# A change to a kernel

A Trainium2 kernel in Tile for eight cores. Each change is traced through the code before it is run; then its result is given, and at the end why.

## The reference

~~~python
import math
import jax, jax.numpy as jnp
from jax import lax
import numpy as np
D_MODEL = 2048
BATCH = 1
SEQ = 512
DEPTH = 1
MIX_WIDTH = D_MODEL
ATTN_WIDTH = MIX_WIDTH // 2
CONV_WIDTH = MIX_WIDTH - ATTN_WIDTH
N_HEADS = 8
HEAD_DIM = ATTN_WIDTH // N_HEADS
QK_DIM = HEAD_DIM // 2
CONV_K = 3
D_FF = ((8 * D_MODEL + 3 * 256 - 1) // (3 * 256)) * 256
N_BUCKETS = 32
MAX_DISTANCE = 128
Q_BLOCK = 128
NORM_EPS = 1e-6
SUBLN_EPS = 1e-5
IN_COLS = 3 * ATTN_WIDTH + 3 * CONV_WIDTH
kernel_name = "hybrid_diffattn_shortconv_sandwich"
def rms_norm(x, g, eps=NORM_EPS):
    xf = x.astype(jnp.float32)
    y = xf * lax.rsqrt(jnp.mean(xf * xf, axis=-1, keepdims=True) + eps)
    return (y * g.astype(jnp.float32)).astype(x.dtype)
def rel_bucket(dist):
    n = jnp.maximum(dist, 0)
    max_exact = N_BUCKETS // 2
    nf = jnp.maximum(n, max_exact).astype(jnp.float32)
    large = max_exact + (jnp.log(nf / max_exact) / math.log(MAX_DISTANCE / max_exact)
                         * (N_BUCKETS - max_exact)).astype(jnp.int32)
    large = jnp.minimum(large, N_BUCKETS - 1)
    return jnp.where(n < max_exact, n, large)
def diff_attention(q, k, v, lam, rel_bias):
    b, s = q.shape[0], q.shape[1]
    nb = s // Q_BLOCK
    scale = QK_DIM ** -0.5
    k_pos = jnp.arange(s, dtype=jnp.int32)
    q_blocks = q.reshape(b, nb, Q_BLOCK, N_HEADS, 2, QK_DIM).transpose(1, 0, 2, 3, 4, 5)
    starts = jnp.arange(nb, dtype=jnp.int32) * Q_BLOCK
    def block(args):
        q_blk, start = args
        q_pos = start + jnp.arange(Q_BLOCK, dtype=jnp.int32)
        dist = q_pos[:, None] - k_pos[None, :]
        bias = jnp.transpose(rel_bias[rel_bucket(dist)], (2, 0, 1)).astype(jnp.float32)
        logits = jnp.einsum('bqhcd,bkhcd->bhcqk', q_blk, k).astype(jnp.float32) * scale
        logits = logits + bias[None, :, None]
        logits = jnp.where(dist >= 0, logits, -jnp.inf)
        p = jax.nn.softmax(logits, axis=-1)
        w = (p[:, :, 0] - lam * p[:, :, 1]).astype(v.dtype)
        return jnp.einsum('bhqk,bkhe->bqhe', w, v)
    o = lax.map(block, (q_blocks, starts))
    return o.transpose(1, 0, 2, 3, 4).reshape(b, s, N_HEADS, HEAD_DIM)
def short_conv(h, w):
    return lax.conv_general_dilated(
        h, w[:, None, :].astype(h.dtype), window_strides=(1,),
        padding=[(CONV_K - 1, 0)], dimension_numbers=('NWC', 'WIO', 'NWC'),
        feature_group_count=h.shape[-1])
def setup_float32(seed: int = 0) -> dict:
    key = jax.random.key(0)
    ks = jax.random.split(key, 20)
    f32 = jnp.float32
    nrm = lambda k, shape, s: jax.random.normal(k, shape, f32) * s
    gain = lambda k, shape: 1.0 + 0.05 * jax.random.normal(k, shape, f32)
    return {
        "x": jax.random.normal(ks[0], (BATCH, SEQ, D_MODEL), f32),
        "w_in": nrm(ks[1], (DEPTH, D_MODEL, IN_COLS), D_MODEL ** -0.5),
        "w_out": nrm(ks[2], (DEPTH, MIX_WIDTH, D_MODEL), MIX_WIDTH ** -0.5),
        "lambda_q1": nrm(ks[3], (DEPTH, QK_DIM), 0.1),
        "lambda_k1": nrm(ks[4], (DEPTH, QK_DIM), 0.1),
        "lambda_q2": nrm(ks[5], (DEPTH, QK_DIM), 0.1),
        "lambda_k2": nrm(ks[6], (DEPTH, QK_DIM), 0.1),
        "subln_gain": gain(ks[7], (DEPTH, HEAD_DIM)),
        "conv_w": nrm(ks[8], (DEPTH, CONV_K, CONV_WIDTH), CONV_K ** -0.5),
        "conv_norm_gain": gain(ks[9], (DEPTH, CONV_WIDTH)),
        "rel_bias": nrm(ks[10], (N_BUCKETS, N_HEADS), 0.5),
        "w_gate": nrm(ks[11], (DEPTH, D_MODEL, D_FF), D_MODEL ** -0.5),
        "w_up": nrm(ks[12], (DEPTH, D_MODEL, D_FF), D_MODEL ** -0.5),
        "w_down": nrm(ks[13], (DEPTH, D_FF, D_MODEL), D_FF ** -0.5),
        "norm_mix_pre": gain(ks[14], (DEPTH, D_MODEL)),
        "norm_mix_post": gain(ks[15], (DEPTH, D_MODEL)),
        "norm_ffn_pre": gain(ks[16], (DEPTH, D_MODEL)),
        "norm_ffn_post": gain(ks[17], (DEPTH, D_MODEL)),
    }
def reference_float32(x, w_in, w_out, lambda_q1, lambda_k1, lambda_q2, lambda_k2, subln_gain,
              conv_w, conv_norm_gain, rel_bias, w_gate, w_up, w_down,
              norm_mix_pre, norm_mix_post, norm_ffn_pre, norm_ffn_post):
    b, s, _ = x.shape
    A, C = ATTN_WIDTH, CONV_WIDTH
    split_at = [A, 2 * A, 3 * A, 3 * A + C, 3 * A + 2 * C]
    for l in range(DEPTH):
        lambda_init = 0.8 - 0.6 * math.exp(-0.3 * l)
        hn = rms_norm(x, norm_mix_pre[l])
        proj = hn @ w_in[l]
        q, k, v, gate_b, gate_c, hc = jnp.split(proj, split_at, axis=-1)
        q = q.reshape(b, s, N_HEADS, 2, QK_DIM)
        k = k.reshape(b, s, N_HEADS, 2, QK_DIM)
        v = v.reshape(b, s, N_HEADS, HEAD_DIM)
        lam = (jnp.exp(jnp.sum(lambda_q1[l].astype(jnp.float32) * lambda_k1[l].astype(jnp.float32)))
               - jnp.exp(jnp.sum(lambda_q2[l].astype(jnp.float32) * lambda_k2[l].astype(jnp.float32)))
               + lambda_init)
        a = diff_attention(q, k, v, lam, rel_bias)
        a = rms_norm(a, subln_gain[l], SUBLN_EPS) * (1.0 - lambda_init)
        a = a.reshape(b, s, A)
        c = gate_b * short_conv(gate_c * hc, conv_w[l])
        c = rms_norm(c, conv_norm_gain[l])
        mix = jnp.concatenate([a, c], axis=-1) @ w_out[l]
        x = x + rms_norm(mix, norm_mix_post[l])
        hn = rms_norm(x, norm_ffn_pre[l])
        f = (jax.nn.silu(hn @ w_gate[l]) * (hn @ w_up[l])) @ w_down[l]
        x = x + rms_norm(f, norm_ffn_post[l])
    return x
_drawn_inputs = setup_float32
def setup_float32(seed=0):
    import zlib
    import numpy as np
    out = dict(_drawn_inputs(seed))
    spreads = {}
    factors = {'lambda_q1': 3.938, 'lambda_k1': 2.858, 'lambda_q2': 8.0}
    for name, (base, spread) in spreads.items():
        noise = np.random.default_rng([zlib.crc32(name.encode()), seed]).standard_normal(out[name].shape)
        drawn = base * np.exp(spread * noise) if base else spread * noise
        out[name] = __import__('jax').numpy.asarray(drawn.astype(out[name].dtype))
    for name, factor in factors.items():
        out[name] = (out[name] * factor).astype(out[name].dtype)
    return out
def setup_inputs():
    return {k: jnp.asarray(v).astype(jnp.bfloat16) for k, v in setup_float32(0).items()}
def reference(**inputs):
    out = reference_float32(**{k: v.astype(jnp.float32) for k, v in inputs.items()})
    return jax.tree.map(lambda v: v.astype(jnp.bfloat16), out)
~~~

## The kernel

This version passes the check below. Parts that the changes do not touch are left out, as marked.

~~~python
import math
import numpy as np
import ml_dtypes
import concourse.bass as bass
from concourse import mybir
BF = mybir.dt.bfloat16
F32 = mybir.dt.float32
ALU = mybir.AluOpType
ACT = mybir.ActivationFunctionType
AX = mybir.AxisListType
SYNC = mybir.DependencyInfo(mybir.DependencyClass.Sync, mybir.DependencyReason.DATA)
GROUPS = [list(range(8))]
ALL = ("core_a", "core_b", "hbm")
D = 2048
S = 512
P = 128
KT = D // P
# ... lines 18 to 25 left out
        "conv_norm_gain": (None, ALL),
    }
def _bucket(n):
    n = max(n, 0)
    if n < 16:
        return n
    v = np.float32(np.log(np.float32(n) / np.float32(16.0))) / np.float32(math.log(8.0)) * np.float32(16.0)
    return min(16 + int(v), 31)
def kernel(tc, ins, outs):
    nc = tc.nc
    out = outs[0]
    ident_np = np.eye(P, dtype=np.float32)
    anti_np = ident_np[::-1].copy()
    sel_np = np.zeros((P, 2, 32), np.float32)
    for r in range(8):
# ... lines 41 to 47 stand in the diff
            if i % 16 == j % 16:
                bsel_np[i, j] = 1.0
    oh_np = np.zeros((33, 384), np.float32)
    for m in range(384):
        dist = 255 - m
        if dist >= 0:
# ... lines 54 to 78 stand in the diff
            if len(chain) >= depth:
                tc.add_manual_dep(d.ins, chain[-depth].ins.name, SYNC, reason="bound the loads in flight")
            chain.append(d)
        def gain(nm):
            g = cp.tile([P, 256], BF, name="g_" + nm)
# ... lines 84 to 108 stand in the diff
        nc.vector.memset(rb[:], NEG)
        nc.gpsimd.dma_start(out=rb[0:32, :], in_=ins["rel_bias"][:, bass.ds(gpid, 1)])
        lamt = cp.tile([P, 4, 64], BF, name="lamt")
        for i, nm in enumerate(("lambda_q1", "lambda_k1", "lambda_q2", "lambda_k2")):
            nc.gpsimd.dma_start(out=lamt[:, i, :], in_=ins[nm].broadcast_to([P, 64]))
        cw = cp.tile([P, 3], BF, name="cw")
        nc.gpsimd.dma_start(out=cw[:], in_=ins["conv_w"][0].rearrange("k c -> c k"))
        cg = cp.tile([P, 1], BF, name="cg")
# ... lines 117 to 125 stand in the diff
            nc.sync.dma_start(out=xt[:, t, :], in_=src.rearrange("a (q f) -> q a f", q=8))
        bsel = cp.tile([P, P], F32, name="bsel")
        nc.sync.dma_start(out=bsel[:], in_=bsel_d[:])
        wo = cp.tile([P, 2, D], BF, name="wo")
        for i in range(2):
            wload(wo[:, i, :], w_out[0, bass.ds(spid * 128 + 1024 * i, 128), :])
        g_mix_post = gain("norm_mix_post")
        g_ffn_pre = gain("norm_ffn_pre")
        g_ffn_post = gain("norm_ffn_post")
        wg = cp.tile([P, KT, FF], BF, name="wg")
        wu = cp.tile([P, KT, FF], BF, name="wu")
        for c0, c1 in ((0, 256), (256, 512), (512, 704)):
            for k0 in range(0, KT, 8):
# ... lines 139 to 144 stand in the diff
        eps6 = cp.tile([P, 1], F32, name="eps6")
# ... lines 146 to 153 stand in the diff
            r = wk.tile([P, w], F32, name=name + "rs", bufs=2)
            nc.scalar.activation(r[:], ln[:], ACT.Exp, scale=-0.5)
            return r
        def rstd_pow(ssq, n, eps, name="r"):
            ms = wk.tile([P, 1], F32, name=name + "ms", bufs=2)
            nc.vector.tensor_scalar(ms[:], ssq, 1.0 / n, eps, op0=ALU.mult, op1=ALU.add)
            r = wk.tile([P, 1], F32, name=name + "rs", bufs=2)
            nc.gpsimd.tensor_tensor(r[:], ms[:], nhalf[:], op=ALU.pow)
            return r
        def row_ssq(src, name):
            junk = wk.tile([P, 256], BF, name="junk", bufs=2)
            ss = wk.tile([P, 1], F32, name=name + "ss", bufs=2)
            nc.scalar.activation(junk[:], src, ACT.Square, accum_out=ss[:])
            pb = bank(name + "pb")
            nc.tensor.matmul(pb[:, 0:1], lhsT=bsel[:], rhs=ss[:], start=True, stop=True)
            return pb[:, 0:1]
        def send(cc, sem, dst, src, **pat):
# ... lines 171 to 186 stand in the diff
                for s in range(4):
                    q = 2 * s + h
                    nc.tensor.matmul(po[32 * s:32 * s + 32, 0:256], lhsT=sel[:, h * 32:(h + 1) * 32],
# ... lines 190 to 255 stand in the diff
        v = cp.tile([P, 4, P], BF, name="v")
        u = cp.tile([P, 2 + S], F32, name="u")
        nc.vector.memset(u[:, 0:2], 0.0)
        aT = cp.tile([P, 4, P], BF, name="aT")
        cT = cp.tile([P, 4, P], BF, name="cT")
        class Plan:
            def __init__(self):
                self.now, self.side, self.n = 0.0, [], 0
            def add(self, gen, delay=0.0):
                self.side.append([self.now + delay, self.n, gen])
                self.n += 1
            def step(self, e):
                before = self.now
                try:
                    d = next(e[2])
                    if callable(d):
                        e[0] = d
                    else:
                        e[0] = self.now + d
                except StopIteration:
                    self.side.remove(e)
            def ready(self, e):
                return e[0]() if callable(e[0]) else e[0] <= self.now
            def run_ready(self):
                while True:
# ... lines 281 to 284 left out
            def dense(self, fn, cost):
                self.run_ready()
                fn()
                self.now += cost
            def until(self, cond):
                self.run_ready()
                while not cond():
                    times = [e[0] for e in self.side if not callable(e[0])]
                    assert times, "nothing left to wait for"
                    self.now = max(self.now, min(times))
                    self.run_ready()
        plan = Plan()
        done = {}
        def has(*keys):
            return lambda: all(done.get(k, 1e9) <= plan.now for k in keys)
        def mark(key, delay=0.0):
            done[key] = plan.now + delay
        def wake(delay):
            def g():
                yield delay
            plan.add(g())
        COL = 1 / 1950.0
# ... lines 307 to 325 stand in the diff
                for i in range(nt):
                    nc.tensor.transpose(pt[:, i * P:(i + 1) * P], vT[:, i * P:(i + 1) * P], ident)
# ... lines 328 to 356 stand in the diff
                yield 1.3
                pss = bank("pss")
                nc.tensor.matmul(pss[0:1, 0:n], lhsT=ones[:, 0:1], rhs=c2[:, 0:n], start=True, stop=True)
                css = wk.tile([1, 256], F32, name="css", bufs=2)
                nc.scalar.copy(css[:, 0:n], pss[0:1, 0:n])
# ... lines 362 to 368 stand in the diff
                yield 2.0
            plan.add(task())
        def attention(t):
            yield has(("qkv", t // 2))
            nk = (t + 1) * P
            qs = slice(t * P, (t + 1) * P)
            lo = max(t - 1, 0) * P
            bw = nk - lo
            s_ = [bank("s0"), bank("s1")]
            for c in range(2):
                cs = slice(64 * c, 64 * c + 64)
                nc.tensor.matmul(s_[c][:, 0:nk], lhsT=qT[cs, qs], rhs=kT[cs, 0:nk], start=True, stop=False, skip_group_check=True)
            for c in range(2):
                nc.tensor.matmul(s_[c][:, lo:nk], lhsT=anti, rhs=hank[:, 256 - bw:256], start=False, stop=True, skip_group_check=True)
            nm = wk.tile([P, 2], F32, name="nm", bufs=3)
            sm = wk.tile([P, 2], F32, name="sm", bufs=3)
            pe = wk.tile([P, 2, 512], BF, name="pe", bufs=2)
            for c in range(2):
                nc.vector.tensor_reduce(nm[:, c:c + 1], s_[c][:, 0:nk], axis=AX.X, op=ALU.max, negate=True)
                nc.scalar.activation(pe[:, c, 0:nk], s_[c][:, 0:nk], ACT.Exp, bias=nm[:, c:c + 1], accum_out=sm[:, c:c + 1])
            r = wk.tile([P, 2], F32, name="rcp", bufs=3)
            nc.vector.reciprocal(r[:], sm[:])
            f1 = wk.tile([P, 1], F32, name="f1", bufs=3)
            nc.vector.scalar_tensor_tensor(f1[:], nlam[:], sm[:, 0:1], r[:, 1:2], op0=ALU.mult, op1=ALU.mult)
            dg = wk.tile([P, P], BF, name="dg", bufs=2)
            nc.vector.tensor_scalar(dg[:], ident, f1[:, 0:1], None, op0=ALU.mult)
            yield 2.6 + 2.2 * nk / 1000
            pw = bank("pw")
            for kt in range(t + 1):
                ks = slice(kt * P, (kt + 1) * P)
                nc.tensor.matmul(pw[:, ks], lhsT=pe[:, 0, ks], rhs=ident, start=True, stop=False)
                nc.tensor.matmul(pw[:, ks], lhsT=pe[:, 1, ks], rhs=dg[:], start=False, stop=True)
            wT = wk.tile([P, 512], BF, name="wT", bufs=2)
            nc.scalar.copy(wT[:, 0:nk], pw[:, 0:nk])
            yield 0.6 + nk / 1200
            po = bank("po")
            for kt in range(t + 1):
                nc.tensor.matmul(po[:, 0:P], lhsT=wT[:, kt * P:(kt + 1) * P], rhs=v[:, kt, :], start=(kt == 0), stop=(kt == t))
            o = wk.tile([P, P], F32, name="o", bufs=2)
            nc.vector.tensor_scalar(o[:], po[:, 0:P], r[:, 0:1], None, op0=ALU.mult)
            junk = wk.tile([P, P], BF, name="junka", bufs=2)
            ss = wk.tile([P, 1], F32, name="ass", bufs=3)
            nc.scalar.activation(junk[:], o[:], ACT.Square, accum_out=ss[:])
            rr = rstd_act(ss[:], P, eps5, name="a")
            ob = wk.tile([P, P], BF, name="ob", bufs=2)
            nc.vector.tensor_scalar(ob[:], o[:], rr[:, 0:1], None, op0=ALU.mult)
            yield 2.6
            pt = bank("apt", BF)
            nc.tensor.transpose(pt[:, 0:P], ob[:], ident)
            nc.scalar.activation(aT[:, t, :], pt[:, 0:P], ACT.Copy, scale=sg8[:, 0:1])
            mark(("a", t), 0.6)
            yield 0.6
        x1 = cp.tile([P, 4, 256], F32, name="x1")
        def row_post(po, g, base, dst, name):
            junk = wk.tile([P, 256], BF, name="junk", bufs=2)
            ss = wk.tile([P, 1], F32, name=name + "ss", bufs=2)
            nc.scalar.activation(junk[:], po, ACT.Square, accum_out=ss[:])
            yield 0.8
            pb = bank(name + "pb")
            nc.tensor.matmul(pb[:, 0:1], lhsT=bsel[:], rhs=ss[:], start=True, stop=True)
            r = rstd_pow(pb[:, 0:1], D, 1e-6, name=name)
            tmp = wk.tile([P, 256], F32, name="tmp", bufs=2)
            nc.vector.scalar_tensor_tensor(tmp[:], po, r[:, 0:1], g[:], op0=ALU.mult, op1=ALU.mult)
            nc.vector.tensor_tensor(dst, tmp[:], base, op=ALU.add)
# ... lines 433 to 440 stand in the diff
                eng(mp[:, n * 512:(n + 1) * 512], pm[n][:])
            plan.now += 8 * 512 * COL
            send(c1, sem_m[t], rs[:, t, :], mp[:], rearrange="R (S a) f -> S (R a) f")
            yield 4.2
            po = sum_rows(rs[:, t, :], "m")
            plan.now += 0.3
            yield 0.0
            yield from row_post(po[:, 0:256], g_mix_post, xt[:, t, :], x1[:, t, :], "nm_")
            junk = wk.tile([P, 256], BF, name="junk", bufs=2)
            ss = wk.tile([P, 1], F32, name="n2ss", bufs=2)
            nc.scalar.activation(junk[:], x1[:, t, :], ACT.Square, accum_out=ss[:])
            yield 3.2
            pb = bank("n2pb")
            nc.tensor.matmul(pb[:, 0:1], lhsT=bsel[:], rhs=ss[:], start=True, stop=True)
            r = rstd_pow(pb[:, 0:1], D, 1e-6, name="n2_")
            hn = wk.tile([P, 256], BF, name="hn", bufs=2)
            nc.vector.scalar_tensor_tensor(hn[:], x1[:, t, :], r[:, 0:1], g_ffn_pre[:], op0=ALU.mult, op1=ALU.mult)
            yield 2.2
            pt = bank("n2pt", BF)
            for b in range(2):
                nc.tensor.transpose(pt[:, b * P:(b + 1) * P], hn[:, b * P:(b + 1) * P], ident)
            hT = wk.tile([P, 256], BF, name="hT", bufs=4)
            nc.vector.tensor_copy(hT[:], pt[:, 0:256])
            send(c1, sem_h[t], h2[:, t], hT[:], repeat="R p f -> S p R f")
            mark(("h2", t), 3.2)
            yield 3.2
        hf = cp.tile([P, 6, S], BF, name="hf")
        def ffn_up(t0, nt):
            n = nt * P
            sl = slice(t0 * P, t0 * P + n)
            def unit(m, p_, w_sb, kts):
                ms = slice(m * P, (m + 1) * P)
# ... lines 473 to 486 stand in the diff
                    nc.tensor.matmul(pu[64:128, 0:n], lhsT=wu[:, kt, 640:704], rhs=mov(h2, t0, nt, kt), start=(kt == 0), stop=(kt == KT - 1), tile_position=(0, 64), skip_group_check=True)
            plan.dense(lambda: unit2(range(KT)), 16 * n * COL)
            sv = wk.tile([P, 256], BF, name="sv", bufs=3)
            nc.scalar.activation(sv[64:128, 0:n], pg[0:64, 0:n], ACT.Silu)
            nc.vector.tensor_tensor(hf[0:64, 5, sl], pu[64:128, 0:n], sv[64:128, 0:n], op=ALU.mult)
            nc.vector.tensor_tensor(hf[64:128, 5, sl], pu[64:128, 0:n], sv[64:128, 0:n], op=ALU.mult)
# ... lines 493 to 499 stand in the diff
            def half(n):
                for m in (n, n + 2):
                    hs = slice(0, 64) if m < 2 else slice(64, 128)
                    nc.tensor.matmul(pd[m][:], lhsT=hf[hs, 5, ts_], rhs=wdl[hs, n * 512:(n + 1) * 512], start=False, stop=True, skip_group_check=True)
            for n in (0, 2, 1, 3):
                plan.dense(lambda: full(n), 5 * 512 * COL)
                if n >= 2:
                    plan.dense(lambda: half(n - 2), 512 * COL)
                    for m, eng in ((n - 2, nc.scalar.copy), (n, nc.vector.tensor_copy)):
                        eng(fp[:, m * 512:(m + 1) * 512], pd[m][:])
            send(c2, sem_f[t], rs2[:, t, :], fp[:], rearrange="R (S a) f -> S (R a) f")
            plan.add(down_post(t))
        def down_post(t):
            yield 4.2
            po = sum_rows(rs2[:, t, :], "f")
            plan.now += 0.3
            ob = wk.tile([P, 256], BF, name="outb", bufs=2)
            yield from row_post(po[:, 0:256], g_ffn_post, x1[:, t, :], ob[:], "nf_")
# ... lines 518 to 530 stand in the diff
        cc1.__exit__(None, None, None)
        wda = cp.tile([P, 5 * D + 1024], BF, name="wda", tag="big")
        wd = wda[:, 0:5 * D].rearrange("p (k f) -> p k f", k=5)
        wdl = wda[:, 5 * D:]
        wload(wdl[0:64, :], ins["w_down"][0, 640:704, 0:1024])
        wload(wdl[64:128, :], ins["w_down"][0, 640:704, 1024:2048])
        for k in range(5):
            wload(wd[:, k, :], ins["w_down"][0, k * P:(k + 1) * P, :])
        rs2 = rs
        ev = cp.tile([P, 4, D], BF, name="ev", tag="hx")
        cc2 = tc.collective(replica_groups=GROUPS, shared_outs=[rs2[:], ev[:]], sems=8)
        c2 = cc2.__enter__()
        sem_f, sem_o = c2.sems[0:4], c2.sems[4:8]
        down(0)
# ... lines 545 to 548 left out
        plan.until(lambda: not plan.side)
        cc2.__exit__(None, None, None)
~~~

## The check

Each version is built for the chip and then run in the instruction-level simulator with its race detector on. The run must end, and the outputs must be finite and agree with the reference within bounds. A version can fail by a data race, a semaphore race, a deadlock, NaN or inf, wrong values, a read of memory that it has not written, or a refusal by the build. The simulator fills memory that was never written with NaN and refuses most reads of bytes that still belong to an earlier tile. Tile gives a tile its slot at its first write; tiles of one tag take their slots in the order in which the code first writes them, while other ready work may be reordered; a deadlock over slots is found when the kernel is built.

## Change 1, to the kernel above

~~~diff
--- before.py
+++ after.py
@@ -41,7 +41,7 @@
         for a in range(16):
             for h in range(2):
                 sel_np[r * 16 + a, h, h * 16 + a] = 1.0
-    cb_np = np.concatenate([ident_np, anti_np, sel_np.reshape(P, 64), np.ones((P, P), np.float32)], axis=1)
+    cb_np = np.concatenate([anti_np, sel_np.reshape(P, 64), np.ones((P, P), np.float32)], axis=1)
     bsel_np = np.zeros((P, P), np.float32)
     for i in range(P):
         for j in range(P):
@@ -54,25 +54,21 @@
             oh_np[_bucket(dist), m] = 1.0
         else:
             oh_np[32, m] = 1.0
-    bsel2_np = np.zeros((P, P), np.float32)
-    for i in range(P):
-        bsel2_np[i, i // 8 * 8:i // 8 * 8 + 8] = 1.0
-    bsel2_d = nc.inline_tensor(bsel2_np, name="bsel2")
+    id_d = nc.inline_tensor(ident_np.astype(ml_dtypes.bfloat16), name="idf")
     cb_d = nc.inline_tensor(cb_np.astype(ml_dtypes.bfloat16), name="cbf")
     bsel_d = nc.inline_tensor(bsel_np, name="bsel")
     oh_d = nc.inline_tensor(oh_np.astype(ml_dtypes.bfloat16), name="onehot")
     bias_d = nc.dram_tensor("bias_scratch", [1, 384], BF)
     x, w_in, w_out = ins["x"], ins["w_in"], ins["w_out"]
-    spid = nc.sync.partition_id()
-    apid = nc.scalar.partition_id()
-    gpid = nc.gpsimd.partition_id()
     import contextlib
     with contextlib.ExitStack() as st:
         cp = st.enter_context(tc.sbuf_pool(name="cp", bufs=1))
         wk = st.enter_context(tc.sbuf_pool(name="wk", bufs=2))
-        ps = st.enter_context(tc.psum_pool(name="ps", bufs=8))
+        ps = st.enter_context(tc.psum_pool(name="ps", bufs=4))
         def bank(name, dtype=F32):
-            return ps.tile([P, 512 if dtype == F32 else 1024], dtype, name=name, tag="ps")
+            return ps.tile([P, 512 if dtype == F32 else 1024], dtype, name=name, tag="ps", bufs=4)
+        def acc(name):
+            return ps.tile([P, 512], F32, name=name, tag="acc", bufs=4)
         chain = []
         def wload(dst, src, depth=3):
             d = nc.sync.dma_start(out=dst, in_=src)
@@ -84,25 +80,34 @@
             src = ins[nm][0, :].rearrange("(q o f) -> q o f", q=8, o=1)
             nc.sync.dma_start(out=g[:], in_=src.broadcast_to([8, 16, 256]))
             return g
-        x0 = cp.tile([P, 4, 256], BF, name="x0")
-        for eng, pid, t0 in ((nc.sync, spid, 0), (nc.scalar, apid, 2)):
-            src = x[0].rearrange("(t r a) (q f) -> r (a q) t f", t=4, r=8, q=8)[bass.ds(pid, 1)][0]
-            eng.dma_start(out=x0[:, t0:t0 + 2, :], in_=src[:, t0:t0 + 2, :])
-        bsel2 = cp.tile([P, P], F32, name="bsel2")
-        nc.scalar.dma_start(out=bsel2[:], in_=bsel2_d[:])
-        g_pre = cp.tile([P, 256], BF, name="g_pre")
-        nc.scalar.dma_start(out=g_pre[:], in_=ins["norm_mix_pre"][0, :].rearrange("(o q f) -> o q f", q=8, o=1).broadcast_to([16, 8, 256]))
-        cb = cp.tile([P, 448], BF, name="cb")
+        ident = cp.tile([P, P], BF, name="ident")
+        nc.scalar.dma_start(out=ident[:], in_=id_d[:])
+        ident = ident[:]
+        g16 = cp.tile([KT, P], BF, name="g16")
+        nc.scalar.dma_start(out=g16[:], in_=ins["norm_mix_pre"][0, :].rearrange("(k p) -> k p", p=P))
+        xn = cp.tile([P, 4, D], BF, name="xn", tag="rs")
+        def load_x(t, c0=0, c1=D):
+            nc.sync.dma_start(out=xn[:, t, c0:c1], in_=x[0, t * P:(t + 1) * P, c0:c1])
+        load_x(0, 0, 1280)
+        load_x(0, 1280, D)
+        load_x(1)
+        spid = nc.sync.partition_id()
+        gpid = nc.gpsimd.partition_id()
+        cb = cp.tile([P, 320], BF, name="cb")
         nc.scalar.dma_start(out=cb[:], in_=cb_d[:])
-        ident, anti, sel, ones = cb[:, 0:128], cb[:, 128:256], cb[:, 256:320], cb[:, 320:448]
+        anti, sel, ones = cb[:, 0:128], cb[:, 128:192], cb[:, 192:320]
         wi = cp.tile([P, 6, KT, 128], BF, name="wi", tag="big")
         def load_wi(i, k0, k1):
             src = w_in[0, k0 * P:k1 * P, bass.ds(spid * 128 + 1024 * i, 128)]
             wload(wi[:, i, k0:k1, :], src.rearrange("(k p) f -> p k f", p=P))
-        for n_, (k0, i) in enumerate((k, i) for k in (0, 8) for i in range(3)):
-            load_wi(i, k0, k0 + 8)
-            if n_ == 2:
-                hold = len(chain)
+        for k0 in (0, 8):
+            for i in (0, 1, 2):
+                load_wi(i, k0, k0 + 8)
+        load_x(2)
+        load_x(3)
+        for k0 in (0, 8):
+            for i in (4, 5, 3):
+                load_wi(i, k0, k0 + 8)
         oh = cp.tile([33, 384], BF, name="oh")
         nc.gpsimd.dma_start(out=oh[:], in_=oh_d[:])
         rb = cp.tile([33, 1], BF, name="rb")
@@ -117,9 +122,6 @@
         nc.gpsimd.dma_start(out=cg[:], in_=ins["conv_norm_gain"].rearrange("o c -> c o"))
         sg = cp.tile([P, 1], BF, name="sg")
         nc.gpsimd.dma_start(out=sg[:], in_=ins["subln_gain"].rearrange("o c -> c o"))
-        for i in (4, 5, 3):
-            for k0 in (0, 8):
-                load_wi(i, k0, k0 + 8)
         xt = cp.tile([P, 4, 256], BF, name="xt")
         for t in range(4):
             src = x[0, bass.ds(spid * 16 + t * 128, 16), :]
@@ -139,6 +141,10 @@
                 for w_sb, nm in ((wg, "w_gate"), (wu, "w_up")):
                     src = ins[nm][0, k0 * P:(k0 + 8) * P, c0:c1]
                     wload(w_sb[:, k0:k0 + 8, c0:c1], src.rearrange("(k p) f -> p k f", p=P))
+        warm = cp.tile([P, 512], BF, name="warm")
+        nc.vector.memset(warm[:], 0.0)
+        onesf = cp.tile([P, P], F32, name="onesf")
+        nc.vector.memset(onesf[:], 1.0)
         nc.scalar.preload_act_table_set("natural_log_exp_and_others")
         nhalf = cp.tile([P, 1], F32, name="nhalf")
         nc.vector.memset(nhalf[:], -0.5)
@@ -146,8 +152,6 @@
         nc.vector.memset(eps6[:], 1e-6)
         eps5 = cp.tile([P, 1], F32, name="eps5")
         nc.vector.memset(eps5[:], 1e-5)
-        onesf = cp.tile([8, P], F32, name="onesf")
-        nc.vector.memset(onesf[:], 1.0)
         def rstd_act(ssq, n, eps, w=1, name="r"):
             ln = wk.tile([P, w], F32, name=name + "ln", bufs=2)
             nc.scalar.activation(ln[:], ssq, ACT.Ln, scale=1.0 / n, bias=eps[:, 0:1])
@@ -171,16 +175,6 @@
             inc = cc.remote_dma_broadcast_einops(dst, src, remote_sem=sem, **pat)
             cc.wait_inc(sem, inc, acquire=[dst])
             return cc.last_trigger
-        def norm_gather(src, g, cc, sem, dst, name):
-            r = rstd_act(row_ssq(src, name), D, eps6, name=name)
-            hn = wk.tile([P, 256], BF, name=name + "hn", bufs=2)
-            nc.vector.scalar_tensor_tensor(hn[:], src, r[:, 0:1], g[:], op0=ALU.mult, op1=ALU.mult)
-            pt = bank(name + "pt", BF)
-            for b in range(2):
-                nc.tensor.transpose(pt[:, b * P:(b + 1) * P], hn[:, b * P:(b + 1) * P], ident)
-            hT = wk.tile([P, 256], BF, name=name + "hT", bufs=4)
-            nc.vector.tensor_copy(hT[:], pt[:, 0:256])
-            return send(cc, sem, dst, hT[:], repeat="R p f -> S p R f")
         def sum_rows(rs, name):
             po = bank(name + "po")
             for h in range(2):
@@ -190,66 +184,71 @@
                                      rhs=rs[:, q * 256:(q + 1) * 256], start=(h == 0), stop=(h == 1),
                                      tile_position=(0, 32 * s), skip_group_check=True)
             return po
-        rs = cp.tile([P, 4, D], BF, name="rs")
-        hx = cp.tile([P, 8, 4, 256], BF, name="hx", tag="hx")
+        hx = cp.tile([P, KT, S], BF, name="hx", tag="hx")
         h2 = cp.tile([P, 4, 8, 256], BF, name="h2")
         cr = cp.tile([8, S], F32, name="cr")
-        cc1 = tc.collective(replica_groups=GROUPS, shared_outs=[hx[:], rs[:], h2[:], cr[:]], sems=14)
-        c1 = cc1.__enter__()
-        sem_x, sem_c, sem_m, sem_h = c1.sems[0:4], c1.sems[4:6], c1.sems[6:10], c1.sems[10:14]
+        bias_ps = bank("biasps")
+        c0t = cp.tile([1, 1], F32, name="c0t")
+        crow = cp.tile([1, 384], BF, name="crow")
+        hank = cp.tile([P, 256], BF, name="hank")
+        nlam = cp.tile([P, 1], F32, name="nlam")
+        sg8 = cp.tile([P, 1], F32, name="sg8")
+        cwf = cp.tile([P, 3], F32, name="cwf")
+        cgf = cp.tile([P, 1], F32, name="cgf")
+        def bias_table():
+            nc.tensor.matmul(bias_ps[0:1, 0:384], lhsT=rb[:], rhs=oh[:], start=True, stop=True)
+            nc.vector.tensor_copy(c0t[:], bias_ps[0:1, 0:1])
+            nc.vector.tensor_scalar(crow[:], bias_ps[0:1, 0:384], c0t[:, 0:1], None, op0=ALU.subtract)
+            nc.gpsimd.dma_start(out=bias_d[:], in_=crow[:])
+            nc.gpsimd.dma_start(out=hank[:], in_=bass.AP(bias_d, 0, [[1, P], [1, 256]]))
+        def small_values():
+            lp = cp.tile([P, 2, 64], F32, name="lp")
+            nc.vector.tensor_tensor(lp[:, 0, :], lamt[:, 0, :], lamt[:, 1, :], op=ALU.mult)
+            nc.vector.tensor_tensor(lp[:, 1, :], lamt[:, 2, :], lamt[:, 3, :], op=ALU.mult)
+            ls = cp.tile([P, 2], F32, name="ls")
+            nc.vector.tensor_reduce(ls[:], lp[:], axis=AX.X, op=ALU.add)
+            le = cp.tile([P, 2], F32, name="le")
+            nc.scalar.activation(le[:], ls[:], ACT.Exp)
+            nc.vector.scalar_tensor_tensor(nlam[:], le[:, 1:2], -0.2, le[:, 0:1], op0=ALU.add, op1=ALU.subtract)
+            nc.vector.tensor_scalar(sg8[:], sg[:], 0.8, None, op0=ALU.mult)
+            nc.vector.tensor_copy(cwf[:], cw[:])
+            nc.vector.tensor_copy(cgf[:], cg[:])
+        gT = cp.tile([P, KT], F32, name="gT")
         ss0 = cp.tile([P, 4], F32, name="ss0")
-        for t in range(4):
-            junk = wk.tile([P, 256], BF, name="junk", bufs=2)
-            nc.scalar.activation(junk[:], x0[:, t, :], ACT.Square, accum_out=ss0[:, t:t + 1])
-        pb0 = bank("pb0")
-        nc.tensor.matmul(pb0[:, 0:4], lhsT=bsel2[:], rhs=ss0[:], start=True, stop=True)
-        r0 = rstd_act(pb0[:, 0:4], D, eps6, w=4, name="r0")
-        hn0 = cp.tile([P, 4, 256], BF, name="hn0")
-        hT0 = cp.tile([P, 4, 2, 8, 16], BF, name="hT0")
-        for g in range(2):
-            pt = bank("pt0", BF)
-            for t in (2 * g, 2 * g + 1):
-                nc.vector.scalar_tensor_tensor(hn0[:, t, :], x0[:, t, :], r0[:, t:t + 1], g_pre[:], op0=ALU.mult, op1=ALU.mult)
-                for b in range(2):
-                    o = (t - 2 * g) * 256 + b * P
-                    nc.tensor.transpose(pt[:, o:o + P], hn0[:, t, b * P:(b + 1) * P], ident)
-            cpy = nc.vector.tensor_copy if g else nc.scalar.copy
+        R = cp.tile([P, S], F32, name="R")
+        R2 = cp.tile([P, S], F32, name="R2")
+        def xpose(t):
+            ts_ = slice(t * P, (t + 1) * P)
+            for k0, k1 in ((0, 4), (4, 10), (10, 16)):
+                n = (k1 - k0) * P
+                pt = bank("xpt", BF)
+                for k in range(k0, k1):
+                    nc.tensor.transpose(pt[:, (k - k0) * P:(k - k0 + 1) * P], xn[:, t, k * P:(k + 1) * P], ident)
+                if k0 == 0:
+                    for k in range(k0, k1):
+                        nc.scalar.activation(hx[:, k, ts_], pt[:, (k - k0) * P:(k - k0 + 1) * P], ACT.Copy, scale=gT[:, k:k + 1])
+                else:
+                    nc.vector.tensor_tensor(hx[:, k0:k1, ts_], pt[:, 0:n].rearrange("p (k f) -> p k f", f=P),
+                                            gT[:, k0:k1].rearrange("p (k o) -> p k o", o=1).broadcast_to([P, k1 - k0, P]), op=ALU.mult)
+        def xstat(t):
+            junk = wk.tile([P, D], BF, name="xjunk", tag="mp", bufs=2)
+            nc.scalar.activation(junk[:], xn[:, t, :], ACT.Square, accum_out=ss0[:, t:t + 1])
+        def xrms(g):
+            sl = slice(g * 256, g * 256 + 256)
+            dgs = wk.tile([P, 256], F32, name="dgs", bufs=1)
             for i in range(2):
-                t = 2 * g + i
-                cp_ins = nc.vector.tensor_copy(hT0[:, t], pt[:, i * 256:(i + 1) * 256].rearrange("p (b a q) -> p b q a", b=2, a=16))
-            if g == 0:
-                for d in chain[hold:hold + 3]:
-                    tc.add_manual_dep(d.ins, cp_ins.ins.name, SYNC, reason="the gather goes first")
-            send(c1, sem_x[g], hx[:, :, 2 * g:2 * g + 2], hT0[:, 2 * g:2 * g + 2].rearrange("p t b q a -> p (t b q a)"), repeat="R p (t f) -> S p R t f", sizes={"t": 2})
-        pb_ = bank("biasps")
-        nc.tensor.matmul(pb_[0:1, 0:384], lhsT=rb[:], rhs=oh[:], start=True, stop=True)
-        c0t = cp.tile([1, 1], F32, name="c0t")
-        nc.vector.tensor_copy(c0t[:], pb_[0:1, 0:1])
-        crow = cp.tile([1, 384], BF, name="crow")
-        nc.vector.tensor_scalar(crow[:], pb_[0:1, 0:384], c0t[:, 0:1], None, op0=ALU.subtract)
-        nc.gpsimd.dma_start(out=bias_d[:], in_=crow[:])
-        hank = cp.tile([P, 256], BF, name="hank")
-        nc.gpsimd.dma_start(out=hank[:], in_=bass.AP(bias_d, 0, [[1, P], [1, 256]]))
-        lp = cp.tile([P, 2, 64], F32, name="lp")
-        nc.vector.tensor_tensor(lp[:, 0, :], lamt[:, 0, :], lamt[:, 1, :], op=ALU.mult)
-        nc.vector.tensor_tensor(lp[:, 1, :], lamt[:, 2, :], lamt[:, 3, :], op=ALU.mult)
-        ls = cp.tile([P, 2], F32, name="ls")
-        nc.vector.tensor_reduce(ls[:], lp[:], axis=AX.X, op=ALU.add)
-        le = cp.tile([P, 2], F32, name="le")
-        nc.scalar.activation(le[:], ls[:], ACT.Exp)
-        nlam = cp.tile([P, 1], F32, name="nlam")
-        nc.vector.scalar_tensor_tensor(nlam[:], le[:, 1:2], -0.2, le[:, 0:1], op0=ALU.add, op1=ALU.subtract)
-        sg8 = cp.tile([P, 1], F32, name="sg8")
-        nc.vector.tensor_scalar(sg8[:], sg[:], 0.8, None, op0=ALU.mult)
-        cwf = cp.tile([P, 3], F32, name="cwf")
-        nc.vector.tensor_copy(cwf[:], cw[:])
-        cgf = cp.tile([P, 1], F32, name="cgf")
-        nc.vector.tensor_copy(cgf[:], cg[:])
+                nc.vector.tensor_scalar(dgs[:, i * P:(i + 1) * P], ident, ss0[:, 2 * g + i:2 * g + i + 1], None, op0=ALU.mult)
+            pr = bank("xr")
+            nc.tensor.matmul(pr[:, 0:256], lhsT=onesf[:], rhs=dgs[:], start=True, stop=True)
+            ln = wk.tile([P, 256], F32, name="xln", bufs=1)
+            nc.scalar.activation(ln[:], pr[:, 0:256], ACT.Ln, scale=1.0 / D, bias=eps6[:, 0:1])
+            nc.scalar.activation(R[:, sl], ln[:], ACT.Exp, scale=-0.5)
+            nc.scalar.activation(R2[:, sl], ln[:], ACT.Exp, scale=-1.0)
         def mov(h, t0, nt, kt):
             q, b = divmod(kt, 2)
             off = b * 128 + q * 16
             if h is hx:
-                return h[:, :, t0:t0 + nt, off:off + 16].rearrange("p r t a -> p t r a")
+                return h[:, kt, t0 * P:(t0 + nt) * P]
             return h[:, t0:t0 + nt, :, off:off + 16]
         qT = cp.tile([P, S], BF, name="qT")
         kT = cp.tile([P, S], BF, name="kT")
@@ -307,19 +306,26 @@
         def mm_units(units, n):
             for u in units:
                 plan.dense(u, n * COL)
-        def proj_qkv(t0, nt):
+        def pieces(p_of, ws, t0, nt, kn):
+            n = nt * P
+            def unit(i, p_, k0):
+                for kt in range(k0, k0 + kn):
+                    nc.tensor.matmul(p_, lhsT=wi[:, i, kt, :], rhs=mov(hx, t0, nt, kt), start=(kt == 0 and i not in (1, 5)), stop=(kt == KT - 1), skip_group_check=True)
+            for k0 in range(0, KT, 8):
+                for i in ws:
+                    for k in range(k0, k0 + 8, kn):
+                        yield lambda i=i, k=k: unit(i, p_of[i], k)
+        def proj_qkv(t0, nt, kn=8):
             n = nt * P
             sl = slice(t0 * P, t0 * P + n)
-            pq, pk, pv = bank("pq"), bank("pk"), bank("pv")
-            def unit(kt):
-                for i, p_ in ((0, pq), (1, pk), (2, pv)):
-                    nc.tensor.matmul(p_[:, 0:n], lhsT=wi[:, i, kt, :], rhs=mov(hx, t0, nt, kt), start=(kt == 0), stop=(kt == KT - 1))
-            for kt in range(KT):
-                plan.dense(lambda: unit(kt), 3 * n * COL)
-            nc.scalar.activation(qT[:, sl], pq[:, 0:n], ACT.Copy, scale=0.125)
-            nc.vector.tensor_copy(kT[:, sl], pk[:, 0:n])
+            qk, pv = acc("pqk"), acc("pv")
+            p_of = {0: qk[:, 0:n], 1: qk[:, 256:256 + n], 2: pv[:, 0:n]}
+            for fn in pieces(p_of, (0, 1, 2), t0, nt, kn):
+                yield fn, kn * n * COL
+            nc.vector.scalar_tensor_tensor(qT[:, sl], p_of[0], 0.125, R[:, sl], op0=ALU.mult, op1=ALU.mult)
+            nc.vector.tensor_tensor(kT[:, sl], p_of[1], R[:, sl], op=ALU.mult)
             vT = wk.tile([P, 256], BF, name="vT", bufs=2)
-            nc.scalar.copy(vT[:, 0:n], pv[:, 0:n])
+            nc.vector.tensor_tensor(vT[:, 0:n], p_of[2], R[:, sl], op=ALU.mult)
             def vtask():
                 yield 1.2
                 pt = bank("vpt", BF)
@@ -328,29 +334,26 @@
                 nc.vector.tensor_copy(v[:, t0:t0 + nt, :], pt[:, 0:n])
                 mark(("qkv", t0 // 2))
             plan.add(vtask())
-        def proj_conv(t0, nt):
+        def proj_conv(t0, nt, kn=8):
             n = nt * P
             g = t0 // 2
             o = t0 * P
-            pc, ph, pg = bank("pgc"), bank("phc"), bank("pgb")
-            def unit(i, p_, kts):
-                for kt in kts:
-                    nc.tensor.matmul(p_[:, 0:n], lhsT=wi[:, i, kt, :], rhs=mov(hx, t0, nt, kt), start=(kt == 0), stop=(kt == KT - 1))
-            def stream(i, p_):
-                for k0 in range(0, KT, 4):
-                    plan.dense(lambda: unit(i, p_, range(k0, k0 + 4)), 4 * n * COL)
-            stream(4, pc)
-            gc = wk.tile([P, 256], F32, name="gc", bufs=2)
-            nc.scalar.copy(gc[:, 0:n], pc[:, 0:n])
-            stream(5, ph)
-            nc.vector.tensor_tensor(u[:, 2 + o:2 + o + n], ph[:, 0:n], gc[:, 0:n], op=ALU.mult)
-            y = wk.tile([P, 256], F32, name="y", bufs=2)
-            nc.vector.tensor_scalar(y[:, 0:n], u[:, 2 + o:2 + o + n], cwf[:, 2:3], None, op0=ALU.mult)
-            nc.vector.scalar_tensor_tensor(y[:, 0:n], u[:, 1 + o:1 + o + n], cwf[:, 1:2], y[:, 0:n], op0=ALU.mult, op1=ALU.add)
-            nc.vector.scalar_tensor_tensor(y[:, 0:n], u[:, o:o + n], cwf[:, 0:1], y[:, 0:n], op0=ALU.mult, op1=ALU.add)
-            stream(3, pg)
+            sl = slice(o, o + n)
+            ch, pg = acc("pch"), acc("pgb")
+            p_of = {4: ch[:, 0:n], 5: ch[:, 256:256 + n], 3: pg[:, 0:n]}
+            for j, fn in enumerate(pieces(p_of, (4, 5, 3), t0, nt, kn)):
+                if j == 5 * 8 // kn:
+                    gc = wk.tile([P, 256], F32, name="gc", bufs=2)
+                    nc.vector.tensor_tensor(gc[:, 0:n], p_of[4], R2[:, sl], op=ALU.mult)
+                    nc.vector.tensor_tensor(u[:, 2 + o:2 + o + n], p_of[5], gc[:, 0:n], op=ALU.mult)
+                    y = wk.tile([P, 256], F32, name="y", bufs=2)
+                    nc.vector.tensor_scalar(y[:, 0:n], u[:, 2 + o:2 + o + n], cwf[:, 2:3], None, op0=ALU.mult)
+                    nc.vector.scalar_tensor_tensor(y[:, 0:n], u[:, 1 + o:1 + o + n], cwf[:, 1:2], y[:, 0:n], op0=ALU.mult, op1=ALU.add)
+                    nc.vector.scalar_tensor_tensor(y[:, 0:n], u[:, o:o + n], cwf[:, 0:1], y[:, 0:n], op0=ALU.mult, op1=ALU.add)
+                    nc.gpsimd.tensor_tensor(y[:, 0:n], y[:, 0:n], R[:, sl], op=ALU.mult)
+                yield fn, kn * n * COL
             c = wk.tile([P, 256], F32, name="c", bufs=2)
-            nc.vector.tensor_tensor(c[:, 0:n], pg[:, 0:n], y[:, 0:n], op=ALU.mult)
+            nc.vector.tensor_tensor(c[:, 0:n], p_of[3], y[:, 0:n], op=ALU.mult)
             c2 = wk.tile([P, 256], BF, name="c2", bufs=2)
             nc.scalar.activation(c2[:, 0:n], c[:, 0:n], ACT.Square)
             def task():
@@ -362,7 +365,7 @@
                 send(c1, sem_c[g], cr[:, o:o + n], css[:, 0:n], repeat="R p f -> S (R p) f")
                 yield 2.6
                 pr = bank("pr")
-                nc.tensor.matmul(pr[:, 0:n], lhsT=onesf[:], rhs=cr[:, o:o + n], start=True, stop=True)
+                nc.tensor.matmul(pr[:, 0:n], lhsT=onesf[0:8, :], rhs=cr[:, o:o + n], start=True, stop=True)
                 rr = rstd_act(pr[:, 0:n], 1024, eps6, w=256, name="c")
                 nc.vector.scalar_tensor_tensor(cT[:, t0:t0 + nt, :].rearrange("p t f -> p (t f)"), c[:, 0:n], cgf[:, 0:1], rr[:, 0:n], op0=ALU.mult, op1=ALU.mult)
                 mark(("c", g), 2.0)
@@ -433,8 +436,9 @@
         def mix(t):
             yield has(("a", t), ("c", t // 2))
             mp = wk.tile([P, D], BF, name="mp", tag="mp", bufs=2)
-            pm = [bank("pm") for _ in range(4)]
+            pm = []
             for n in range(4):
+                pm.append(bank("pm"))
                 for i, l in ((0, aT), (1, cT)):
                     nc.tensor.matmul(pm[n][:], lhsT=l[:, t, :], rhs=wo[:, i, n * 512:(n + 1) * 512], start=(i == 0), stop=(i == 1))
                 eng = nc.vector.tensor_copy if n % 2 else nc.scalar.copy
@@ -473,14 +477,14 @@
                 for kt in kts:
                     nc.tensor.matmul(p_[:, 0:n], lhsT=w_sb[:, kt, ms], rhs=mov(h2, t0, nt, kt), start=(kt == 0), stop=(kt == KT - 1))
             for m in range(5):
-                pg, pu = bank("pg"), bank("pu")
+                pg, pu = acc("pg"), acc("pu")
                 for w_sb, p_ in ((wg, pg), (wu, pu)):
                     for k0 in range(0, KT, 4):
                         plan.dense(lambda: unit(m, p_, w_sb, range(k0, k0 + 4)), 4 * n * COL)
                 sv = wk.tile([P, 256], BF, name="sv", bufs=3)
                 nc.scalar.activation(sv[:, 0:n], pg[:, 0:n], ACT.Silu)
                 nc.vector.tensor_tensor(hf[:, m, sl], pu[:, 0:n], sv[:, 0:n], op=ALU.mult)
-            pg, pu = bank("pg"), bank("pu")
+            pg, pu = acc("pg"), acc("pu")
             def unit2(kts):
                 for kt in kts:
                     nc.tensor.matmul(pg[0:64, 0:n], lhsT=wg[:, kt, 640:704], rhs=mov(h2, t0, nt, kt), start=(kt == 0), stop=(kt == KT - 1), tile_position=(0, 0), skip_group_check=True)
@@ -493,7 +497,7 @@
         def down(t):
             ts_ = slice(t * P, (t + 1) * P)
             fp = wk.tile([P, D], BF, name="fp", tag="mp", bufs=2)
-            pd = [bank("pd") for _ in range(4)]
+            pd = [acc("pd") for _ in range(4)]
             def full(n):
                 for k in range(5):
                     nc.tensor.matmul(pd[n][:], lhsT=hf[:, k, ts_], rhs=wd[:, k, n * 512:(n + 1) * 512], start=(k == 0), stop=False, skip_group_check=True)
@@ -518,13 +522,60 @@
             send(c2, sem_o[t], ev[:, t], ob[:], repeat="R (q a) f -> S (R a) (q f)", sizes={"q": 8})
             nc.sync.dma_start(out=out[0, t * P:(t + 1) * P, :], in_=ev[:, t])
         order = st.enter_context(tc.manual_schedule(engines={mybir.EngineType.PE}))
-        for t in range(4):
-            plan.add(attention(t))
-            plan.add(mix(t))
-        proj_qkv(0, 2)
-        proj_qkv(2, 2)
-        proj_conv(0, 2)
-        proj_conv(2, 2)
+        pw_ = bank("warm")
+        for _ in range(7):
+            nc.tensor.matmul(pw_[:], lhsT=warm[:, 0:P], rhs=warm[:], start=True, stop=True)
+        gps = bank("gps", BF)
+        nc.tensor.transpose(gps[:, 0:KT], g16[:], ident[0:KT, 0:KT])
+        nc.vector.tensor_copy(gT[:], gps[:, 0:KT])
+        xpose(0)
+        xpose(1)
+        bias_table()
+        xstat(0)
+        xstat(1)
+        xrms(0)
+        small_values()
+        plan.now = 7.0
+        for j, (fn, cost) in enumerate(proj_qkv(0, 2)):
+            plan.now = max(plan.now, 6.6 + 1.456 * j)
+            plan.dense(fn, cost)
+        plan.add(attention(0))
+        plan.add(attention(1))
+        plan.until(lambda: plan.now > 16.0)
+        xpose(2)
+        xpose(3)
+        xstat(2)
+        xstat(3)
+        xrms(1)
+        rs = cp.tile([P, 4, D], BF, name="rs", tag="rs")
+        cc1 = tc.collective(replica_groups=GROUPS, shared_outs=[rs[:], h2[:], cr[:]], sems=10)
+        c1 = cc1.__enter__()
+        sem_c, sem_m, sem_h = c1.sems[0:2], c1.sems[2:6], c1.sems[6:10]
+        plan.now += 3.0
+        conv0, qkv1 = proj_conv(0, 2), proj_qkv(2, 2, kn=4)
+        j, left = 0, True
+        while j < 6 or left:
+            if j < 6 and (plan.now >= 18.0 + 1.456 * j or not left):
+                fn, cost = next(conv0)
+                j += 1
+            else:
+                nx = next(qkv1, None)
+                if nx is None:
+                    left = False
+                    continue
+                fn, cost = nx
+            plan.dense(fn, cost)
+            if j == 6:
+                j = 7
+                assert next(conv0, None) is None
+        plan.add(mix(0))
+        plan.add(mix(1))
+        plan.add(attention(2))
+        plan.add(attention(3))
+        for fn, cost in proj_conv(2, 2, kn=4):
+            plan.dense(fn, cost)
+        plan.add(mix(2))
+        plan.add(mix(3))
         plan.until(has(("h2", 0), ("h2", 1)))
         ffn_up(0, 2)
         plan.until(has(("h2", 2), ("h2", 3)))
~~~

### Trace

1. Hunks in order.
- Constants: `cb_np` loses the identity, `bsel2` goes, `id_d` is added, and `spid`/`gpid` move down.
- PSUM: tag `ps` shrinks from 8 to 4 bufs; new tag `acc` has 4.
- Loads: `x0`, `bsel2`, `g_pre` are replaced by `ident`, `g16` and `xn` (tag `rs`); `cb` becomes 320 wide; the `hold` gate is dropped and the `wi` loads are reordered.
- `warm`, and `onesf` as [128,128].
- `norm_gather` is removed. `hx` becomes a local [128,16,512] tile, with `xpose`, `xstat`, `xrms`, `R`, `R2`, `gT`.
- `mov`; `pieces`; `proj_qkv` and `proj_conv` become generators with two groups per bank.
- `mix`, `ffn_up` and `down` change their bank calls.
- Main order: `cc1` is entered late with 10 semaphores, and `rs` takes tag `rs` after `xn`.

2. Constants. `cb` is 128+64+128 = 320 columns, and the slices `0:128`, `128:192`, `192:320` match. `ident` is filled by its own DMA and then rebound to an AP, so `ident[0:KT, 0:KT]` still indexes it. `apid`, `hold`, `x0` and `g_pre` have no later use in the printed lines.

3. Gain column. `g16` is [16,128] with row k holding gains 128k to 128k+127. The transpose writes `gps[:, 0:16]` in BF from BF, an even count at unit step, and `gT[p,k]` becomes gain 128k+p. That matches `hx[:, k, ts_]`, where k is the column block of x.

4. `xpose`. Groups (0,4), (4,10), (10,16) use 512, 768 and 768 BF columns of a 1024-column bank. The first group reads x columns 0:512 and the second 512:1280, both in `load_x(0, 0, 1280)`; the third ends at 2048. ACT takes a [P,1] scale; VectorE takes one PSUM input and one broadcast SBUF input of shape [128,6,128]. For t=3 the destination is columns 384:512. All 16 blocks and 512 columns are written before `mov` reads them.

5. Norm algebra. `dgs` is diag(ss) for two tiles; ones^T times it puts the sum of token j in column j of every partition. `R = exp(-0.5 ln(mean+eps))` and `R2 = exp(-ln)`. q, k and v get one R. For the convolution, `p_of[4]*R2*p_of[5]` supplies both R factors per token before the shift, and `y*R` supplies gate_b's. The values agree with the reference. The GpSimd multiply touches only SBUF `y` and `R`.

6. Two groups in one bank: does k's group lose its sums? `start=(kt == 0 and i not in (1, 5))`. With kn=8 the pieces are q0-7, k0-7, v0-7, q8-15, k8-15, v8-15. q's kt=0 clears the bits of the whole bank and sets columns 0:256. k's kt=0 has no start, finds columns 256:512 clear and overwrites; kt=1 onward adds. No second start hits that bank. This is the idiom the Trainium skill gives on its PSUM page: first_mm only on the first matmul issued in the bank, disjoint columns. With kn=4 the order is q0,q4,k0,k4, the same property. For the convolution 4 starts and 5 does not. PE order is fixed by `manual_schedule`, so k cannot overtake q.

7. Early reads in `proj_conv`. With kn=8, `j == 5`: pieces 3 and 4 (weights 4 and 5, k0=8) were run by the caller before the sixth `next`. With kn=4, `j == 10`: pieces 6 to 9 finish weights 4 and 5. The following matmuls write `pg`, a different bank, so there is no collision with the VectorE read. `u[:, o:...]` for o=256 reads columns the first half wrote; `conv0` is exhausted by the `j == 6` assertion before `proj_conv(2, 2)`.

8. The interleave loop. At j=6 it sets 7 and drains `conv0`; while `left` holds, only `qkv1` advances, and its exhaustion emits the q, k, v evacuation and `vtask`. If `qkv1` ends first, `not left` forces `conv0`. Both terminate. The earlier `until(now > 16)` finds `vtask` due at about 14.93+1.2 = 16.13, so its assertion has a time; both attention generators wake after the mark.

9. `acc` slots. qkv(0) takes 2; `conv0` and `qkv1` together take 4. qkv(0)'s two release after VectorE reads that need only `R`, already issued. `proj_conv(2, 2)` needs `conv0`'s pair, whose readers are VectorE and GpSimd. `down` takes exactly 4 in the order 0,2,1,3, and each is freed by a copy after its `half`. No release needs a later PE instruction, so there is no cycle.

10. `ps` slots: can four banks deadlock? Most banks (`pm`, `pw`, `xpt`, `pb`) are freed by ACT or VectorE alone. The exceptions are `sum_rows`' `po`, held until after the `pb` matmul, and the `s0`/`s1` pair, which needs both banks before `hank`. Four `po` held together, or three at an attention start, would lock. Each mix adds 8*512/1950 = 2.1 to `plan.now`, while `pb` is due about 1.1 after its `po`; dense steps are at most 1.05. About two `po` overlap. Attentions 2 and 3 start near time 37, when `mix(0)` has already sent and its `po` is about 2.1 later. The unseen lines of `run_ready` decide tie order, but no printed timing reaches the limit. `pe` (2 bufs) is freed by attentions 0 and 1 well before.

11. `xn` to `rs`: can a peer write into `rs` while `xn` is being read? `rs` has tag `rs`, bufs=1, and is named in `shared_outs` at `cc1`, entered after `xpose(3)` and `xstat(3)` in code. Its slot cannot be given until all readers of `xn` release it, and the peers' sends belong to that collective. `ev` uses the same form over `hx`. The slot rule orders it.

12. Semaphores: `c1.sems[0:2]`, `[2:6]`, `[6:10]` are 10 distinct ones, indexed by g in 0..1 and t in 0..3, each incremented by one send. `hx` no longer crosses cores, so dropping `sem_x` loses no needed wait: local writes are tracked. `c1`, `rs` and `sem_c` are bound before any task that uses them runs.

13. Space. Removed per partition: 2048+512+512+256+2048+2048 = 7424, and the small `r0` tiles of `rstd_act`. Added: `ident` 256, `g16` 256, `warm` 1024, `gT` 64, `R` and `R2` 4096, `dgs` and `xln` 2048, about 7744. `xn` and `xjunk` share existing tags. Growth is a few hundred bytes. PSUM is 4+4 banks of 2 KiB, exactly 8.

14. Remaining initialisation. `warm` and `onesf` are memset; `onesf[0:8, :]` matches `cr`'s eight partitions. `ss0` columns 2g and 2g+1 are written by `xstat` before `xrms(g)`. `nlam`, `hank`, `sg8` and `cwf` are produced ahead of their users.

15. Forecast. No fault is certain. The riskiest new access is k's unstarted accumulation in the shared bank, closed by q's `start` on the same bank earlier in fixed PE order. Next is `rs` over `xn`, closed by the single slot. The residual risk is a slot cycle in the four-bank `ps` tag. A pass is the likeliest result.

Verdict before the run: it passes the check (chance of passing: 77 in 100).

### Result

The version passed the check.

## Why change 1 passed

A near version gave wrong values:

~~~text
AssertionError: relative error 6.100271e-01 > 2e-2
assert 0.6100271001688832 < 0.02
~~~

From that version to this one:

~~~diff
--- before.py
+++ after.py
@@ -311,5 +311,5 @@
             def unit(i, p_, k0):
                 for kt in range(k0, k0 + kn):
-                    nc.tensor.matmul(p_, lhsT=wi[:, i, kt, :], rhs=mov(hx, t0, nt, kt), start=(kt == 0), stop=(kt == KT - 1), skip_group_check=True)
+                    nc.tensor.matmul(p_, lhsT=wi[:, i, kt, :], rhs=mov(hx, t0, nt, kt), start=(kt == 0 and i not in (1, 5)), stop=(kt == KT - 1), skip_group_check=True)
             for k0 in range(0, KT, 8):
                 for i in ws:
~~~

The place most at risk is the bank that now holds two sums. `p_of = {0: qk[:, 0:n], 1: qk[:, 256:256 + n], 2: pv[:, 0:n]}` puts q and k in one bank, and `proj_conv` puts weights 4 and 5 in `ch`. `pieces` runs q over kt 0-7, k over 0-7, v over 0-7, then returns to q at kt 8.

The deciding rule is on the Trainium skill's PSUM page: a matmul that opens a group clears the written-bits of the whole 2 KiB bank in the quadrants it writes, and a later matmul without that flag overwrites wherever the bit is clear.

With `start=(kt == 0 and i not in (1, 5))`, only q (or weight 4) clears the shared bank. Column group 256:512 is then clear, so k's kt 0 overwrites it and kt 1 onward adds. The clearing matmul goes first because `pieces` issues it first and PE is under `tc.manual_schedule`.

The near version has `start=(kt == 0)`. k's kt 0 clears q's bits, so q's kt 8 overwrites and kt 0-7 are lost; weight 4 suffers alike. With `kn=4` the same half goes. k, v, weights 5 and 3 keep their sums. The message, 6.100271e-01 against 2e-2, names no tensor, but this line alone differs.

On a chip. No chip run of this version is shown, and a pass in the simulator leaves that open.

The trace in hindsight. The forecast was right; step 6 decided it, with the correct order of pieces.

Step 9: "whose readers are VectorE and GpSimd" is false: every read of `ch` and `pg` is `nc.vector`; GpSimd touches only `y` and `R`, both in SBUF. Its "No release needs a later PE instruction" is false: `pd[0]` is freed after `half(0)`, issued after `full(2)`; four slots cover that.

Step 10: "dense steps are at most 1.05" is false: `unit2` costs 16*256/1950 = 2.10 and `full` 5*512/1950 = 1.31. That step also leaned on left-out `run_ready` lines and estimated times. Step 11 leaned on unprinted collective entry behaviour for the peers.

The pass settles the `ps` slot doubt for the build, and `rs` over `xn` in the simulator.

To carry over. When a change packs two accumulation groups into one PSUM bank on the same quadrants and interleaves their matmuls, list the issue order and check that only the first matmul in that bank and those quadrants carries the clearing flag and that the groups use disjoint columns.
